# A change to a kernel

A Trainium2 kernel in raw Bass. Each change is traced through the code before it is run; then its result is given, and at the end why.

## The inputs

From the reference program:

~~~python
D_MODEL = 1024
BATCH = 1
SEQ = 512
DEPTH = 1
N_META = 16
BLOCK = 128
N_PAD = BLOCK - N_META
HG_HEADS = 4
HG_DK = 128
HG_DV = 128
HG_WIDTH = HG_HEADS * HG_DK
AT_QHEADS = 8
AT_KVHEADS = 2
AT_GROUP = AT_QHEADS // AT_KVHEADS
AT_HDIM = 64
AT_WIDTH = AT_QHEADS * AT_HDIM
AT_KV_WIDTH = AT_KVHEADS * AT_HDIM
WINDOW = 128
IN_COLS = 4 * HG_WIDTH + AT_WIDTH + 2 * AT_KV_WIDTH + 2 * D_MODEL
PK_HEADS = 8
N_KEYS = 128
N_EXPERTS = N_KEYS * N_KEYS
D_QUERY = 256
D_HALF = D_QUERY // 2
TOPK = 16
TOK_BLOCK = 256
EPS = 1e-6
kernel_name = "hybrid_hgrn2_swa_sink_peer_block"
_drawn_inputs = setup_inputs
def setup_inputs(seed: int = 0) -> dict:
    key = jax.random.key(seed)
    ks = jax.random.split(key, 17)
    f32 = jnp.float32
    nrm = lambda k, shape, s: jax.random.normal(k, shape, f32) * s
    return {
        "x": nrm(ks[0], (BATCH, SEQ, D_MODEL), 1.0),
        "meta_tokens": nrm(ks[1], (N_META, D_MODEL), 1.0),
        "mix_norm_g": 1.0 + nrm(ks[2], (DEPTH, D_MODEL), 0.02),
        "w_in": nrm(ks[3], (DEPTH, D_MODEL, IN_COLS), D_MODEL ** -0.5),
        "b_gate": nrm(ks[4], (DEPTH, 2 * D_MODEL), 0.02),
        "hg_lb_logits": nrm(ks[5], (DEPTH + 1, HG_WIDTH), 0.1),
        "hg_norm_g": 1.0 + nrm(ks[6], (DEPTH, HG_HEADS * HG_DV), 0.02),
        "attn_sinks": nrm(ks[7], (DEPTH, AT_QHEADS), 0.5),
        "w_branch_hg": nrm(ks[8], (DEPTH, HG_HEADS * HG_DV, D_MODEL), (HG_HEADS * HG_DV) ** -0.5),
        "w_branch_attn": nrm(ks[9], (DEPTH, AT_WIDTH, D_MODEL), AT_WIDTH ** -0.5),
        "w_out": nrm(ks[10], (DEPTH, D_MODEL, D_MODEL), D_MODEL ** -0.5),
        "ffn_norm_g": 1.0 + nrm(ks[11], (DEPTH, D_MODEL), 0.02),
        "peer_w_q": nrm(ks[12], (DEPTH, D_MODEL, PK_HEADS * D_QUERY), D_MODEL ** -0.5),
        "peer_subkeys": nrm(ks[13], (DEPTH, PK_HEADS, 2, N_KEYS, D_HALF), D_HALF ** -0.5),
        "peer_u": nrm(ks[14], (DEPTH, N_EXPERTS, D_MODEL), D_MODEL ** -0.5),
        "peer_v": nrm(ks[15], (DEPTH, N_EXPERTS, D_MODEL), 0.5),
        "final_norm_g": 1.0 + nrm(ks[16], (D_MODEL,), 0.02),
    }
def setup_inputs(seed=0):
    import zlib
    import numpy as np
    out = dict(_drawn_inputs(seed))
    spreads = {}
    factors = {'b_gate': 4.14, 'hg_norm_g': 2.715, 'attn_sinks': 61.629, 'final_norm_g': 8.19}
    for name, (base, spread) in spreads.items():
        noise = np.random.default_rng([zlib.crc32(name.encode()), seed]).standard_normal(out[name].shape)
        drawn = base * np.exp(spread * noise) if base else spread * noise
        out[name] = __import__('jax').numpy.asarray(drawn.astype(out[name].dtype))
    for name, factor in factors.items():
        out[name] = (out[name] * factor).astype(out[name].dtype)
    return out
~~~

## The kernel

This version passes the check below. Parts that the changes do not touch are left out, as marked.

~~~python
from contextlib import ExitStack
import concourse.bass as bass
from concourse import mybir
F32 = mybir.dt.float32
F32R = mybir.dt.float32r
U32 = mybir.dt.uint32
BF16 = mybir.dt.bfloat16
ALU = mybir.AluOpType
ACT = mybir.ActivationFunctionType
AX_X = mybir.AxisListType.X
P = 128
D = 1024
DC = D // P
TOK = 512
TT = TOK // P
META = 16
LEN = META + TOK
# ... lines 18 to 21 left out
NCH = TOK // CH
# ... lines 23 to 31 left out
NK = 128
# ... lines 33 to 35 left out
CAND = sum(PAIRS)
LOWEST = -3.0e38
Z_META = 10
Z_REST = 12
N_Z = Z_META + Z_REST
N_GATE = 16
T_GATE = N_Z
T_BRANCH = T_GATE + N_GATE
T_OUT = T_BRANCH + DC
T_KEYS = T_OUT + DC
T_WQ = T_KEYS + 2
N_TILES = T_WQ + RS
HELD = (5, 6, 7)
DENSE = TOK - P
DTILES = TT - 1
GRP = 4
NGRP = NK // GRP
GT = 32
NPIECE = DENSE // GT
BATCH = 8
PB = GT // BATCH
EXTRA = GT
XP = EXTRA // GT
UCOLS = DENSE - EXTRA
UP = UCOLS // GT
QUAD = P // GT
PIECES = [*range(XP, NPIECE), *range(XP)]
NBATCH = DENSE // BATCH
NMAIN = UCOLS // BATCH
XBATCH = NBATCH - NMAIN
FILL = (5, 5, 6)
GROUP = len(FILL)
U_TOP = 20
LAG = 56
# ... lines 70 to 75 stand in the diff
SUMS_POS, SUMS_I, SUMS_J = U_TOP - 6, U_TOP - 5, U_TOP - 3
U_BY_POOL = LAG - 4
G_FIRST = 12
ITEMS = 2 * P
SLOTS = 4
ITEMS_FIRST = SLOTS
DOTS = 32
FIN_LOAD = NK - 13
FIN_AT = NK - 4
GATES_TURN = 24
GATES_HG = 24
GATES_MID = 8
GATES_AT = 256
HEADS = TT * AQ // 2
HD_AT = 2
TURNED = 12
SPAN = LEN // 2
XSUM_AT = 4
SQUARES_FIRST = 6
SCAN_AT = 9
WARM = (9, 0, 2, 0)
PER = P // CH
assert GATES_TURN + TT * GATES_HG + GATES_MID + GATES_AT == N_GATE * 3 * DC
EARLY = 2 * P
SPLIT = (("hi", "hi"), ("hi", "lo"), ("lo", "hi"))
def need(eng, semaphore, value):
    if not (isinstance(value, int) and value <= 0):
        eng.wait_ge(semaphore, value)
def gates_before(n):
    return GATES_TURN + TT * GATES_HG + GATES_MID + min(GATES_AT, GATES_AT * 2 * n // (2 * HEADS + 1))
def gate_blocks_done(first, last):
    return range(first // (3 * DC), last // (3 * DC))
def items_before(m):
    paired = ITEMS_FIRST + (45 * min(m, NPAIR) + 15) // 16
    return min(ITEMS, paired + max(m - NPAIR, 0))
def extra_before(batch):
    return min(EXTRA, 4 * batch // 5)
def batch_tokens(batch):
    return (EXTRA + batch * BATCH) % DENSE
# ... lines 115 to 125 left out
def build(nc, xT, x, params, sinks, ffn_g, final_g, wstream, uT, u, v, gates_dram, acc_dram, out):
    ctx = ExitStack()
    with ctx:
# ... lines 129 to 155 left out
        zr = at("zr", [P, Z_REST, TOK], F32, Z + Z_META * LEN * 4)
        f_z, v_z, ak_z, av_z = zm[:, 0:4], zm[:, 4:8], zm[:, 8], zm[:, 9]
        q_z, og_z, aq_z = zr[:, 0:4], zr[:, 4:8], zr[:, 8:12]
        gates = at("gates", [P, N_GATE, TOK], F32, G0)
# ... lines 160 to 165 left out
        qi = at("qi", [P, HH, TOK], F32, E + 8448)
# ... lines 167 to 184 left out
        o_hg = at("o_hg", [P, HH, TOK], F32, B)
        osig = at("osig", [P, HH, TOK], F32, B + 8192)
        ohg = {k: at("ohg" + k, [P, HH, TOK], F32R, Z + i * 8192) for i, k in enumerate(("hi", "lo"))}
        oat = {k: at("oat" + k, [P, 4, TOK], F32R, E + i * 8192) for i, k in enumerate(("hi", "lo"))}
        m = {k: at("m" + k, [P, DC, TOK], F32R, A + i * 16384) for i, k in enumerate(("hi", "lo"))}
        mtmp = at("mtmp", [P, 2, 2, TOK], F32, B)
# ... lines 191 to 196 left out
        hT = {k: at("hT" + k, [P, DC, TOK], F32R, G0 + i * 16384) for i, k in enumerate(("hi", "lo"))}
        keyparts = at("keyparts", [P, 2, RS, NK], F32R, E + 16384)
        keys = {"hi": keyparts[:, 0], "lo": keyparts[:, 1]}
        halfscore = at("halfscore", [P, 2, TT, 2, NK], F32, 60416 + 8 * UCOLS * 4)
        q2 = {k: at("q2" + k, [P, 2, TOK], F32R, A + i * 4096) for i, k in enumerate(("hi", "lo"))}
# ... lines 202 to 222 left out
        dots = at("dots", [P, P], F32, C + 3968)
        pick_w = at("pick_w", [P, P], F32, C + 4480)
        col_g = at("col_g", [P, DENSE], F32, C + 4992)
        hot_w = at("hot_w", [P, 2, 2, BATCH // 2, NK, 2], BF16, 52224)
        hot_l = at("hot_l", [P, 2, 2, BATCH // 2, NK, 2], BF16, E + 4096)
        lanes = at("lanes", [P, NK, 2], BF16, C + 1536)
        ident_w = at("ident_w", [P, P], BF16, C + 2560)
        tab_ji = at("tab_ji", [P, 2, TT - 1, P], BF16, E + 10240)
        tab_g = at("tab_g", [P, 3, TT - 1, P], BF16, E + 4096)
        tab_x = at("tab_x", [EXTRA, 3, P], BF16, C + 4992)
        piece = [at("piece0", [P, NK, GT], F32, 35840), at("piece1", [P, NK, GT], F32, E + 16384)]
        uraw = at("uraw", [P, 2, D], F32, RING)
        uw = {k: at("uw" + k, [P, 2, D], F32R, RING + 8192 + i * 8192) for i, k in enumerate(("hi", "lo"))}
        act0 = at("act0", [P, 19, UCOLS], F32, 60416)
        act1 = at("act1", [P, 19, UCOLS], F32, A)
        act2 = at("act2", [P, 9, UCOLS], F32, Z + Z_META * LEN * 4 + 12288)
        act3 = [at(f"act3_{i}", [P, UCOLS], F32, o) for i, o in enumerate((C + 6528, E + 12288, E + 14848, 58880))]
        act4 = at("act4", [P, 2 * DC, TOK], F32, G0)
        gidx_x = at("gidx_x", [P, EXTRA], U32, C + 7936)
        dots_x = at("dots_x", [P, EXTRA], F32, C + 8064)
        pick_x = at("pick_x", [P, P], F32, E + 13696)
        ynat_x = at("ynat_x", [P, XP, D], F32, 60416 + 16 * UCOLS * 4)
        vraw = at("vraw", [P, 2, D], F32, E + 4096)
        vw = {k: at("vw" + k, [P, 2, D], F32R, 35840 + i * 8192) for i, k in enumerate(("hi", "lo"))}
        act_w = {k: at("aw" + k, [P, 2, DENSE], F32R, 52224 + i * 3072) for i, k in enumerate(("hi", "lo"))}
        gmat = at("gmat", [P, 2, NPIECE, GRP, GT], F32, E + 16384)
        prod = at("prod", [P, 2, DENSE], F32, E + 28672)
        rows = [at(f"rows{s}", [P, D], F32, E + o) for s, o in enumerate((32768, 45056, 36864, 40960))]
        fin_o = at("fin_o", [P, TT, D], F32, G0)
        fin_g = at("fin_g", [P, D], F32, G0 + 16384)
        fin_sq = at("fin_sq", [P, D], F32, G0 + 20480)
        def tokens_in_pieces(t):
            return t.rearrange("p (c t) -> p c t", t=GT)
        stores = [tokens_in_pieces(act0[:, i]) for i in range(16)] + [tokens_in_pieces(act2[:, i]) for i in range(9)]
        ACC_STORES = range(16, 25)
        ACC_BACK = (NK - 12, NK - 10, NK - 8)
        stores += [tokens_in_pieces(act3[0][:])]
        stores += [act4[:, 0:UP, i * GT:(i + 1) * GT] for i in range((P + EXTRA) // GT)]
        HOLE_STORES = range(26, len(stores))
        stores += [tokens_in_pieces(act1[:, i]) for i in range(19)] + [tokens_in_pieces(act3[1][:])]
        stores += [tokens_in_pieces(act0[:, i]) for i in range(16, 19)]
        stores += [tokens_in_pieces(act3[i][:]) for i in (2, 3)]
        assert len(stores) == LAG
        def stored_act(n):
            return stores[n % LAG]
        ps = ctx.enter_context(nc.psum_tensor("ps", [P, 8, 512], F32))
        vec, poo = sem("vec"), sem("poo")
        names = """g_first avm_ok akx_ok ones_ok par_in sink_in acc_in fin_in consts early_in early_in1 early_hi early_lo xsq_ok xadd_ok xsum_ok sd_ok rstd_ok z_copied gate_copied yhi_ok y_ok w_hi w_lo w_used z_out
            gate_out lb_exp lb_max f_sig og_sig hg_ok tr_mm tr_out_v tr_out_s upd_mm state_ok wsc_mm within_ok
            o_mm o_sum osd_ok on_ok ot_mm gate_sig ohg_f ohg_hi ohg_ok asc_mm amax aexp anorm atr_mm atr_out apv_mm
            oat_hi oat_ok br_f m_hi m_ok acc_mm ffn_in acc_ok ss_ok ysd_ok ynat_ok ht_mm ht_hi ht_ok q_hi q_ok s_mm s_out s_half
            s_used tops_ok topf_ok step_ok cand_ok soft soft_exp gate_ok pos_ok posb_mm isteps_ok jsteps_ok isum_mm jsum_mm ei_ok ej_ok gidx_ok
            ei_mm gate_mm ej_mm lanes_ok ti_ok tj_ok tg_ok hot_ok g_mm g_out
            ynx_in gx_ok wx_gelu wx_ok wx_mm acc_out acc_back u_hi u_lo v_hi v_lo u_mm gelu_ok prod_ok aw_hi aw_ok v_mm o2_mm o2_out item_ok dots_gelu dots_ok
            fss_ok fsd_ok fin_ok stored"""
        S = {n: sem(n) for n in names.split()}
        w_in, g_store, u_in, v_in, gm_in = ([sem(f"{n}{k}") for k in range(2)] for n in ("w_in", "g_store", "u_in", "v_in", "gm_in"))
        row_in = [sem(f"row_in{s}") for s in range(SLOTS)]
        xt_in = [sem(f"xt_in{c}") for c in range(DC)]
        block = ctx.enter_context(nc.Block())
        words = [ps[:, bank, :].bitcast(BF16) for bank in (2, 3)]
        ji_words, hm_words = (words[k][:, 0:2 * DENSE].rearrange("p (a t) -> p a t", a=2) for k in range(2))
        def lo_words(first, last):
            return words[0][:, 2 * DENSE + first:2 * DENSE + last] if last <= 2 * P else \
                words[1][:, 2 * DENSE + first - 2 * P:2 * DENSE + last - 2 * P]
        def step_of(c, a):
            n = (c * TOP + a) % (2 * TOP - 2)
            return steps[0][:, n] if n < 14 else steps[1][:, n - 14] if n < 22 else steps[2][:, n - 22]
        def grid(t):
            return t.rearrange("p (t h k) -> p t h k", t=TT, h=RH)
        def key_step(c, a):
            return step_f[:].rearrange("p t (h c) a -> p t h c a", c=2)[:, :, :, c, a:a + 1].to_broadcast([P, TT, RH, TOP])
        @block.sync
        def _(sp):
            sp.dma_start(raw[:, 0, 0:EARLY], wstream[0, :, 0:EARLY]).then_inc(S["early_in"], 16)
            sp.dma_start(xt[:, 0, :], xT[:, 0, :]).then_inc(xt_in[0], 16)
            sp.dma_start(raw[:, 1, 0:EARLY], wstream[1, :, 0:EARLY]).then_inc(S["early_in1"], 16)
            sp.dma_start(xt[:, 1, :], xT[:, 1, :]).then_inc(xt_in[1], 16)
            sp.dma_start(raw[:, 0, EARLY:D], wstream[0, :, EARLY:D]).then_inc(w_in[0], 16)
            sp.dma_start(xt[:, 2, :], xT[:, 2, :]).then_inc(xt_in[2], 16)
            sp.dma_start(raw[:, 1, EARLY:D], wstream[1, :, EARLY:D]).then_inc(w_in[1], 16)
            for c in range(3, DC):
                sp.dma_start(xt[:, c, :], xT[:, c, :]).then_inc(xt_in[c], 16)
            sp.dma_start(sink[:], sinks.to_broadcast([P, AQ])).then_inc(S["sink_in"], 16)
            with sp.Fori(1, N_TILES // 2, 1) as it:
                for k in range(2):
                    sp.wait_ge(S["w_lo"], it * 2 + (k - 1))
                    sp.dma_start(raw[:, k, :], wstream[bass.ds(it * 2 + k, 1)].rearrange("o p d -> p (o d)")
                                 ).then_inc(w_in[k], 16)
            def load_u(n, block=None):
                sp.dma_start(uraw[:, n % 2, :], uT[n] if block is None else block).then_inc(u_in[n % 2], 16)
            for k in range(2):
                sp.wait_ge(S["w_lo"], N_TILES - 1 + k)
                load_u(k)
            with sp.Fori(1, U_TOP // 2 + 1, 1) as it:
                for k in range(2):
                    sp.wait_ge(S["u_lo"], it * 2 + (k - 1))
                    load_u(k, uT[bass.ds(it * 2 + k, 1)].rearrange("o p d -> p (o d)"))
            def next_u(n):
                sp.wait_ge(S["u_lo"], n - 1)
                load_u(n)
            def next_v(m):
                need(sp, S["v_lo"], m - 1)
                sp.dma_start(vraw[:, m % 2, :], v[m * P:(m + 1) * P]).then_inc(v_in[m % 2], 16)
            def next_gates(g, half):
                need(sp, S["prod_ok"], (g - 1) * GRP)
                own = slice(half * NPIECE // 2, (half + 1) * NPIECE // 2)
                sp.dma_start(gmat[:, g % 2, own].rearrange("p c i t -> p (c i t)"),
                             gates_dram[g, :, own.start * GRP * GT:own.stop * GRP * GT]).then_inc(gm_in[g % 2], 16)
            for n in range(U_TOP + 2, LAG - 2):
                next_u(n)
            sp.wait_ge(S["g_mm"], DENSE // 4)
            next_v(0)
            next_u(LAG - 2)
            sp.wait_ge(g_store[0], 16 * NPIECE // 2)
            sp.wait_ge(g_store[1], 16 * (NPIECE // 2 - 1))
            sp.wait_ge(S["g_first"], 16)
            next_gates(0, 0)
            next_gates(0, 1)
            next_u(LAG - 1)
            next_v(1)
            next_u(LAG)
            next_u(LAG + 1)
            sp.wait_ge(g_store[1], 16 * NPIECE // 2)
            next_gates(1, 0)
            next_gates(1, 1)
            next_v(2)
            next_v(3)
            next_u(LAG + 2)
            next_u(LAG + 3)
            for m in range(NK):
                if LAG + m + 4 < NK:
                    next_u(LAG + m + 4)
                if m + 4 < NK:
                    next_v(m + 4)
                for half in range(2):
                    if (m + 2) % GRP == (GRP - 1 + 2 * half) % GRP and (m + 2 - 2 * half) // GRP + 2 in range(2, NGRP):
                        next_gates((m + 2 - 2 * half) // GRP + 2, half)
                if m in ACC_BACK:
                    tt = 1 + ACC_BACK.index(m)
                    if tt == 1:
                        sp.wait_ge(S["acc_out"], 16)
                        sp.wait_ge(S["prod_ok"], LAG + ACC_STORES[-1] + 1)
                    sp.dma_start(acc[:, tt, :], acc_dram[:, tt - 1, :]).then_inc(S["acc_back"], 16)
                if m == FIN_LOAD:
                    sp.wait_ge(S["u_mm"], NK)
                    sp.wait_ge(S["prod_ok"], LAG + HOLE_STORES[-1] + 1)
                    sp.dma_start(fin_g[:], final_g.to_broadcast([P, D])).then_inc(S["fin_in"], 16)
            for tt in range(TT - 1):
                sp.wait_ge(S["fin_ok"], tt + 1)
                sp.dma_start(out[tt * P:(tt + 1) * P, :], fin_o[:, tt, :]).then_inc(S["stored"], 16)
            for n in range(2):
                half = slice(n * 512, (n + 1) * 512)
                sp.wait_ge(S["fin_ok"], TT + n)
                sp.dma_start(out[(TT - 1) * P:TT * P, half], fin_o[:, TT - 1, half]).then_inc(S["stored"], 16)
            sp.wait_ge(S["stored"], 16 * (TT + 1))
        @block.gpsimd
        def _(pool):
            chain = Chain(pool, poo)
            pool.memset(ones[:], 1.0).then_inc(S["ones_ok"], 1)
            pool.memset(eps[:], EPS)
            pool.iota(iota[:], [[1, P]], base=0, channel_multiplier=0, allow_small_or_imprecise_dtypes=True)
            pool.memset(ident[:], 0.0)
            pool.memset(bandmask[:], 0.0)
            pool.memset(within[:], 0.0)
            chain.done(pool.memset(chunkmask[:], 1.0))
            chain.done(pool.affine_select(out=ident[:], in_=ident[:], compare_op=ALU.not_equal, fill=1.0,
                                          base=0, pattern=[[-1, P]], channel_multiplier=1))
            chain.done(pool.affine_select(out=bandmask[:, 0:P], in_=bandmask[:, 0:P], compare_op=ALU.is_gt,
                                          fill=HIDDEN, base=0, pattern=[[1, P]], channel_multiplier=-1))
            chain.done(pool.affine_select(out=bandmask[:, P:BAND], in_=bandmask[:, P:BAND], compare_op=ALU.is_ge,
                                          fill=HIDDEN, base=0, pattern=[[-1, P]], channel_multiplier=1))
            for r in range(P // CH):
                band = chunkmask[r * CH:(r + 1) * CH, :]
                chain.done(pool.affine_select(out=band, in_=band, compare_op=ALU.is_ge, fill=0.0,
                                              base=0, pattern=[[1, CH]], channel_multiplier=-1))
            pool.sem_inc(S["consts"], 1)
            def split_lo(n, k, dst):
                pool.wait_ge(S["w_hi"], n + 1)
                pool.tensor_tensor(dst["lo"], raw[:, k, :], dst["hi"].bitcast(F32), ALU.subtract).then_inc(S["w_lo"], 1)
            def slot(k):
                return {part: w[part][:, k, :] for part in w}
            pool.wait_ge(S["w_lo"], 3)
            def scale_blocks(first, last, dst, shift, copied, ok):
                with pool.Fori(first // 2, last // 2, 1) as it:
# ... lines 408 to 442 left out
            def u_split(n):
                pool.wait_ge(S["u_hi"], n + 1)
                pool.tensor_tensor(uw["lo"][:, n % 2, :], uraw[:, n % 2, :], uw["hi"][:, n % 2, :].bitcast(F32),
# ... lines 446 to 455 left out
            for n in range(2, U_TOP + 1):
                if n == U_TOP - 1:
# ... lines 458 to 460 left out
                if n == U_TOP:
# ... lines 462 to 469 left out
                if n in (6, 7):
                    own = slice((n - 6) * TT // 2, (n - 5) * TT // 2)
# ... lines 472 to 474 left out
            def gather(q):
                n = EXTRA + q
# ... lines 477 to 481 left out
            for f in range(U_BY_POOL - U_TOP - 1):
                u_split(U_TOP + 1 + f)
                while ahead < EXTRA and ahead - SLOTS < extra_before(min(NMAIN, f // 2 * GROUP + f % 2 + 1)):
                    gather_x(ahead)
                    ahead += 1
                if f == U_FILL - 1:
# ... lines 488 to 490 left out
            assert ahead == EXTRA
            pool.wait_ge(S["u_hi"], LAG + 2)
# ... lines 493 to 503 left out
        def turned_hT(part, n):
            return hT[part][:, n % 2 * 4:(n % 2 + 1) * 4, n // 2 * P:(n // 2 + 1) * P]
        @block.scalar
        def _(act):
# ... lines 508 to 554 left out
            def z_tiles(first, last, dst, shift, meta):
                with act.Fori(first // 2, last // 2, 1) as it:
# ... lines 557 to 577 left out
            for tt in range(TT):
# ... lines 579 to 583 left out
                own = slice(tt * PER, (tt + 1) * PER)
# ... lines 585 to 665 left out
            for g in range(QUAD):
                act.dma_start(ynat_x[g * GT:(g + 1) * GT, 0, :], ynat[0:GT, 1, :]).then_inc(S["ynx_in"], 16)
            split_hi(T_WQ + 1, 1)
            mean_square(3)
            turned_hi(2)
            turned_hi(3)
            act.wait_ge(S["acc_ok"], 2 * TT)
            act.wait_ge(S["ynat_ok"], TT)
            act.dma_start(acc_dram, acc[:, 1:TT, :]).then_inc(S["acc_out"], 16)
            def u_split(n, k):
                act.wait_ge(u_in[k], (n - k) * 8 + 16)
                need(act, S["u_mm"], n - 1)
                act.activation(uw["hi"][:, k, :], uraw[:, k, :], ACT.Copy).then_inc(S["u_hi"], 1)
            for n in range(RS + 1):
                if n == RS:
                    act.wait_ge(S["w_used"], T_KEYS + RS)
                    u_split(1, 1)
                if n < RS:
                    act.wait_ge(S["w_used"], T_KEYS + n + 1)
                    need(act, S["s_mm"], n - 1)
                    act.activation(q2["hi"][:, n % 2, :], ps[:, n % 2, :], ACT.Copy).then_inc(S["q_hi"], 1)
                    if T_WQ + n + 2 < N_TILES:
                        split_hi(T_WQ + n + 2, n % 2)
                if n >= 1:
                    act.wait_ge(S["s_mm"], n)
                    need(act, S["s_out"], n - 2)
                    bank = 2 + (n - 1) % 2 * 2
                    act.activation(halfscore[:, (n - 1) % 2].rearrange("p (b t) a n -> p b (t a n)", b=2), ps[:, bank:bank + 2, :],
                                   ACT.Copy).then_inc(S["s_half"], 1)
                if n == RS - 2:
                    u_split(0, 0)
            def gelu(n):
                act.wait_ge(S["u_mm"], n + 1)
                if n == ACC_STORES[0]:
                    act.wait_ge(S["acc_out"], 16)
                if n == LAG - 1:
# ... lines 702 to 708 stand in the diff
                act.wait_ge(S["fss_ok"], tt + 1)
                act.activation(rowstat[:, 1, tt:tt + 1], rowstat[:, 0, tt:tt + 1], ACT.Sqrt, bias=eps[:],
                               scale=1.0 / D).then_inc(S["fsd_ok"], 1)
            def v_split(m):
                act.wait_ge(v_in[m % 2], m // 2 * 16 + 16)
                need(act, S["v_mm"], m - 1)
                act.activation(vw["hi"][:, m % 2, :], vraw[:, m % 2, :], ACT.Copy).then_inc(S["v_hi"], 1)
            def weight_hi(m):
                act.wait_ge(S["prod_ok"], m + 1)
                need(act, S["v_mm"], m - 1)
                act.activation(act_w["hi"][:, m % 2, :], prod[:, m % 2, :], ACT.Copy).then_inc(S["aw_hi"], 1)
            for n in range(U_TOP):
                if n == 2:
                    act.wait_ge(S["tops_ok"], RS)
                    act.activation(top_f[:], top_i[:], ACT.Copy).then_inc(S["topf_ok"], 1)
                if n == 13:
                    act.wait_ge(S["soft"], 1)
                    act.activation(gate[:], gate[:], ACT.Exp).then_inc(S["soft_exp"], 1)
                if n == SUMS_I:
                    act.wait_ge(S["isum_mm"], 1)
                    act.activation(ei[:], grid(ps[:, 6, :]), ACT.Copy).then_inc(S["ei_ok"], 1)
                    act.activation(tab_ji[:, 1], ps[:, 6, P:TOK].rearrange("p (t k) -> p t k", k=P), ACT.Copy).then_inc(S["ti_ok"], 1)
                    act.wait_ge(S["gate_ok"], 1)
                    act.activation(tab_g[:, 0], gate[:, 1:TT].rearrange("p t h k -> p t (h k)"), ACT.Copy).then_inc(S["tg_ok"], 1)
                if n == SUMS_J:
                    act.wait_ge(S["jsum_mm"], 1)
                    act.activation(ej[:], grid(ps[:, 7, :]), ACT.Copy).then_inc(S["ej_ok"], 1)
                    act.activation(tab_ji[:, 0], ps[:, 7, P:TOK].rearrange("p (t k) -> p t k", k=P), ACT.Copy).then_inc(S["tj_ok"], 1)
                if n < U_TOP - 1:
                    u_split(n + 2, n % 2)
                    gelu(n)
            def gates_out(batch):
                o, s = batch // PB, batch % PB
                c = PIECES[o]
# ... lines 743 to 750 left out
                if s == PB - 1:
                    act.wait_ge(S["g_out"], (o + 1) * 2 * PB)
                    there = gates_dram[:, :, c * GRP * GT:(c + 1) * GRP * GT].rearrange("g j r -> j g r")
                    here = piece[o % 2][:].rearrange("p (g i) t -> p g (i t)", i=GRP)
                    first = 0
                    if o == NPIECE - 1:
                        first = G_FIRST
                        act.dma_start(there[:, 0:first], here[:, 0:first]).then_inc(S["g_first"], 16)
                    act.dma_start(there[:, first:NGRP], here[:, first:NGRP]).then_inc(g_store[o % 2], 16)
            for batch in range(NMAIN):
                group, s = divmod(batch, GROUP)
                if s != 1:
                    n = U_TOP + 2 * group + s // 2
                    u_split(n + 1, (n + 1) % 2)
                    gelu(n - 1)
                if batch == NMAIN - 3:
                    act.wait_ge(S["item_ok"], EXTRA)
                    for g in range(QUAD):
                        ins = act.activation(pick_x[0:GT, g * GT:(g + 1) * GT], dots_x[g * GT:(g + 1) * GT, 0:GT], ACT.Gelu)
                    ins.then_inc(S["wx_gelu"], 1)
                gates_out(batch)
            for n in range(U_TOP + U_FILL - 1, LAG):
                if n == LAG - 3:
# ... lines 774 to 777 left out
                f = n - (U_TOP + U_FILL - 1)
                for batch in range(min(NMAIN + 2 * f, NBATCH), min(NMAIN + 2 * f + 2, NBATCH)):
                    gates_out(batch)
                if n == LAG - 2:
# ... lines 782 to 785 left out
            for vb in range(NK):
                n = LAG + vb
# ... lines 788 to 794 left out
                if vb - 1 in summed:
                    c = summed.index(vb - 1)
                    act.wait_ge(S["item_ok"], EXTRA + DOTS * (c + 1))
                    act.activation(dots[:, c * DOTS:(c + 1) * DOTS], dots[:, c * DOTS:(c + 1) * DOTS], ACT.Gelu
                                     ).then_inc(S["dots_gelu"], 1)
                if vb == FIN_AT:
                    act.wait_ge(S["item_ok"], EXTRA + ITEMS)
# ... lines 802 to 809 left out
        def _(dve):
# ... lines 811 to 858 left out
            for n in range(2):
                own = slice(n * HH // 2, (n + 1) * HH // 2)
# ... lines 861 to 889 left out
            for s in range(2):
                kv = slice(s * HD, (s + 1) * HD)
# ... lines 892 to 902 left out
            def natural(tt):
                own = slice(tt * PER, (tt + 1) * PER)
# ... lines 905 to 910 left out
            def gated(tt):
                own = slice(tt * P, (tt + 1) * P)
# ... lines 913 to 917 left out
            for c in range(NCH):
                if c * CH % P == 0:
# ... lines 920 to 922 left out
                    for r in range(PER):
                        own = slice(r * CH, (r + 1) * CH)
# ... lines 925 to 928 left out
                if c < NCH - 1:
# ... lines 930 to 932 left out
                    for h in range(HH):
                        head = slice(h * P, (h + 1) * P)
# ... lines 935 to 968 left out
            def attention_lo(tt):
                own = slice(tt * P, (tt + 1) * P)
# ... lines 971 to 1118 left out
            tile1 = lambda t, g: t[0:GT, 1].rearrange("p h k -> p (h k)")[:, g * GT:(g + 1) * GT]
            for g in range(QUAD):
                ins = dve.scalar_tensor_tensor(out=gidx_x[g * GT:(g + 1) * GT, 0:GT], in0=tile1(ei, g), scalar=float(NK),
# ... lines 1122 to 1125 left out
            def u_split(n):
                dve.wait_ge(S["u_hi"], n + 1)
                dve.tensor_tensor(uw["lo"][:, n % 2, :], uraw[:, n % 2, :], uw["hi"][:, n % 2, :].bitcast(F32),
# ... lines 1129 to 1133 left out
            def weigh(m):
# ... lines 1135 to 1139 left out
                dve.wait_ge(S["gelu_ok"], m + 1)
                need(dve, S["aw_ok"], m - 1)
                own = tokens_in_pieces(prod[:, m % 2, :])
                dve.tensor_copy(own[:, 0:XP], gmat[:, g % 2, 0:XP, m % GRP, :])
                dve.tensor_tensor(own[:, XP:NPIECE], stored_act(m), gmat[:, g % 2, XP:NPIECE, m % GRP, :],
                                  ALU.mult).then_inc(S["prod_ok"], 1)
# ... lines 1146 to 1154 left out
            def item(q):
                n, k = EXTRA + q, q % P
# ... lines 1157 to 1168 left out
            def scaled(tt):
# ... lines 1170 to 1173 left out
                for own in [slice(0, D)] if tt < TT - 1 else [slice(0, 512), slice(512, D)]:
# ... lines 1175 to 1183 left out
            def hots(batch):
                s, first = batch % 2, batch_tokens(batch)
                own = slice(first, first + BATCH)
# ... lines 1187 to 1195 left out
                dve.tensor_tensor(at_j, at_j, over_rows(lo_words(first, first + BATCH)), ALU.mult).then_inc(S["hot_ok"], 1)
            dve.wait_ge(S["ynx_in"], 16 * QUAD)
            for batch in range(NMAIN):
# ... lines 1199 to 1201 left out
                if batch == NMAIN - 2:
                    dve.wait_ge(S["wx_gelu"], 1)
                    own = pick_x[0:GT, :]
                    chain.done(dve.tensor_tensor(own, own, gate[0:GT, 1].rearrange("p h k -> p (h k)"), ALU.mult))
# ... lines 1206 to 1212 left out
            u_split(LAG - 4)
            u_split(LAG - 3)
            u_split(LAG - 2)
# ... lines 1216 to 1218 left out
            u_split(LAG - 1)
            u_split(LAG)
            weight_lo(0)
            u_split(LAG + 1)
# ... lines 1223 to 1226 left out
            for vb in range(NK):
                first, last = items_before(vb), items_before(vb + 1)
                middle = (first + last) // 2 if vb < NPAIR else first
                if LAG + vb + 2 < NK:
                    u_split(LAG + vb + 2)
                for q in range(first, middle):
# ... lines 1233 to 1240 left out
                if vb - 2 in summed:
                    c = summed.index(vb - 2)
                    own = slice(c * DOTS, (c + 1) * DOTS)
# ... lines 1244 to 1258 left out
        def _(pe):
            def three(dst, lhs, rhs, first, last):
                for i, (a, b) in enumerate(SPLIT):
                    ins = pe.matmul(dst, lhs[a], rhs[b], start=first and i == 0, stop=last and i == 2)
                return ins
            def parts(t, *index):
                return {k: t[k].__getitem__((slice(None),) + index) for k in t}
            def project(k, rhs, dst):
                for c in range(DC):
                    own = parts(rhs, c, slice(META, LEN)) if rhs is y else parts(rhs, c)
                    ins = three(dst, parts(w, k, slice(c * P, (c + 1) * P)), own, c == 0, c == DC - 1)
                return ins
            halves = [slice(b * SPAN, (b + 1) * SPAN) for b in range(2)]
# ... lines 1272 to 1326 left out
            def gate_products(first, last):
                for i in range(first, last):
# ... lines 1329 to 1337 left out
            for n in range(TURNED):
# ... lines 1339 to 1341 left out
                tile = lambda tt: slice(META + tt * P, META + (tt + 1) * P)
# ... lines 1343 to 1346 left out
                elif n < 10:
                    srcs = [kk[:, h, tile(n - 5) if n < 9 else slice(0, META)] for h in range(HH)]
# ... lines 1349 to 1359 left out
            def chunk(c):
                return slice(c * CH, (c + 1) * CH)
            def rows(c):
                return slice(c * CH % P, c * CH % P + CH)
            def update(tt):
                pe.wait_ge(S["state_ok"], tt * PER + 1)
                for h in range(HH):
                    head = slice(h * P, (h + 1) * P)
                    for r in range(PER if tt < TT - 1 else PER - 1):
                        own = slice(r * CH, (r + 1) * CH)
# ... lines 1370 to 1392 left out
            def turn_outputs(tt):
                pe.wait_ge(S["on_ok"], tt + 1)
                for r in range(PER):
                    own = slice(r * P, (r + 1) * P)
                    ins = pe.transpose(ps[:, tt % 2, own], o_nat[:, own], ident[:])
                ins.then_inc(S["ot_mm"], 1)
            for h in range(HH):
                head = slice(h * P, (h + 1) * P)
# ... lines 1401 to 1419 left out
            def scores(p):
                tt, c = p // 4, p % 4
                need(pe, S["amax"], p)
                halves = [slice(s * HD, (s + 1) * HD) for s in range(2)]
# ... lines 1424 to 1447 left out
            def values(p):
# ... lines 1449 to 1453 left out
                heads = [(s, slice(s * HD, (s + 1) * HD)) for s in range(2)]
# ... lines 1455 to 1473 left out
            for c in range(DC):
# ... lines 1475 to 1479 left out
                for side, src in enumerate((ohg, oat)):
                    if c == 0 and side == 1:
                        pe.wait_ge(S["oat_ok"], TT)
                    for q in range(4):
                        ins = three(ps[:, 2 * s + side, :], parts(w, s, slice((side * 4 + q) * P, (side * 4 + q + 1) * P)),
                                    parts(src, q), q == 0, q == 3)
# ... lines 1486 to 1488 left out
            def out_product(n, c, weights):
                return three(ps[:, n, :], parts(m, c, slice(n // 2 * P, (n // 2 + 1) * P)), weights, c == 0, c == DC - 1)
            for c in range(HELD[0]):
                pe.wait_ge(S["w_lo"], T_OUT + c + 1)
                pe.wait_ge(S["m_ok"], c + 1)
                for n in (4, 5, 6, 7, 0, 1, 2, 3) if c == 0 else range(2 * TT):
                    if c == 0 and n in (0, 2):
                        pe.wait_ge(S["br_f"], DC - 1 + n // 2)
                    ins = out_product(n, c, parts(w, c % 2, slice(n % 2 * 512, (n % 2 + 1) * 512)))
                ins.then_inc(S["w_used"], 1)
            def turn_ynat(tt):
                pe.wait_ge(S["ynat_ok"], tt + 1)
                for c in range(DC):
                    ins = pe.transpose(ps[:, 2 * tt + c // 4, c % 4 * P:(c % 4 + 1) * P],
                                       ynat[:, tt, c * P:(c + 1) * P], ident[:])
                    if c % 4 == 3:
                        ins.then_inc(S["ht_mm"], 1)
            for tt in range(TT):
                for n in (2 * tt, 2 * tt + 1):
                    for c in HELD:
                        if n == 0:
                            pe.wait_ge(S["w_lo"], T_OUT + c + 1)
                            pe.wait_ge(S["m_ok"], c + 1)
                        ins = out_product(n, c, parts(held[c], slice(n % 2 * 512, (n % 2 + 1) * 512)))
                    if n < 2 * TT - 1:
                        ins.then_inc(S["acc_mm"], 1)
                    else:
                        ins.then_inc(S["w_used"], len(HELD))
                if tt:
                    turn_ynat(tt - 1)
            def early_queries(n, half, chunks=range(DC)):
                own = slice(half * 2 * P, (half + 1) * 2 * P)
                for c in chunks:
                    ins = three(ps[:, n, own], parts(w, n, slice(c * P, (c + 1) * P)), parts(hT, c, own),
                                c == 0, c == DC - 1)
                return ins
            pe.wait_ge(S["w_lo"], T_WQ + 1)
            pe.wait_ge(S["ht_ok"], TT)
            early_queries(0, 0)
            pe.wait_ge(S["w_lo"], T_WQ + 2)
            early_queries(1, 0, range(0, DC // 2))
# ... lines 1530 to 1538 stand in the diff
            def u_block(n, k):
                u_ready(n)
                for c in range(DC):
                    ins = u_step(n, k, c)
                ins.then_inc(S["u_mm"], 1)
            for n in range(RS + 1):
                if n < 2:
                    early_queries(n, 1).then_inc(S["w_used"], 1)
                elif n < RS:
                    pe.wait_ge(S["w_lo"], T_WQ + n + 1)
                    need(pe, S["q_ok"], n - 1)
                    project(n % 2, hT, ps[:, n % 2, :]).then_inc(S["w_used"], 1)
                if n == RS:
                    u_block(0, 0)
                if n >= 1:
                    r = n - 1
                    pe.wait_ge(S["q_ok"], n)
                    need(pe, S["s_half"], r - 1)
                    for tt in range(TT):
                        bank, first, own = 2 + r % 2 * 2 + tt // 2, tt % 2 * 2 * NK, parts(q2, r % 2, slice(tt * P, (tt + 1) * P))
                        pe.matmul(ps[:, bank, first:first + 2 * NK].rearrange("p (a n) -> p a n", a=2), own["hi"],
                                  keyparts[:, :, r, :], start=True, stop=False)
                        ins = pe.matmul(ps[:, bank, first:first + NK], own["lo"], keys["hi"][:, r], start=False, stop=True)
                    ins.then_inc(S["s_mm"], 1)
            def added(bank, tiles):
                for i, t in enumerate(tiles):
                    ins = pe.matmul(ps[:, bank, :], identr[:], t, start=i == 0, stop=i == len(tiles) - 1)
                return ins
            def turned_picks(dst, tab):
                for tt in range(TT - 1):
                    ins = pe.transpose(dst[:, tt * P:(tt + 1) * P], tab[:, tt, :], ident_w[:])
                return ins
            for n in range(1, U_TOP):
                if n == SUMS_POS:
# ... lines 1573 to 1579 left out
                    added(7, [step_of(1, b) for b in range(TOP)]).then_inc(S["jsum_mm"], 1)
                    pe.wait_ge(S["ti_ok"], 1)
                    pe.wait_ge(S["lanes_ok"], 1)
                    turned_picks(ji_words[:, 1], tab_ji[:, 1]).then_inc(S["ei_mm"], 1)
                u_ready(n)
                for c in range(DC):
                    if n == SUMS_J and c == DC // 2:
                        pe.wait_ge(S["tj_ok"], 1)
                        turned_picks(ji_words[:, 0], tab_ji[:, 0]).then_inc(S["ej_mm"], 1)
                    if n == SUMS_J + 1 and c == 0:
                        pe.wait_ge(S["tg_ok"], 2)
                        for part in range(2):
                            turned_picks(hm_words[:, part], tab_g[:, part])
                        for tt in range(TT - 1):
                            ins = pe.transpose(lo_words(tt * P, (tt + 1) * P), tab_g[:, 2, tt, :], ident_w[:])
                        ins.then_inc(S["gate_mm"], 1)
                    ins = u_step(n, n % 2, c)
                ins.then_inc(S["u_mm"], 1)
            def gate_batch(batch, own):
                pe.wait_ge(S["hot_ok"], batch + 1)
                for q in range(2):
                    bank = 4 + own % 2 * 2 + q
                    need(pe, S["g_out"], 2 * batch + (q - 3))
                    s = own % 2
                    for t in range(4):
                        for i, part in enumerate((hot_w[:, s, 0], hot_w[:, s, 1], hot_l[:, s, 0])):
                            ins = pe.matmul(ps[:, bank, t * P:(t + 1) * P], part[:, q * 2 + t // 2, :, t % 2], hot_l[:, s, 1, q * 2 + t // 2, :, t % 2],
                                            start=i == 0, stop=i == 2)
                    ins.then_inc(S["g_mm"], 1)
            def gate_groups(it, first, last):
                for own in range(first * GROUP, last * GROUP):
                    group, s = divmod(own, GROUP)
                    gate_batch(it * (LOOPED * GROUP) + own, own)
                    for chunk_ in range(sum(FILL[:s]), sum(FILL[:s + 1])):
# ... lines 1614 to 1620 stand in the diff
            gate_groups(0, 0, LOOPED)
            with pe.Fori(1, NGROUP // LOOPED, 1) as it:
                gate_groups(it, 0, LOOPED)
            gate_groups(0, NGROUP // LOOPED * LOOPED, NGROUP)
            for batch in range(NMAIN - 2, NBATCH):
                n = U_TOP + U_FILL - 1 + (batch - (NMAIN - 2)) // 2
                if batch == NMAIN - 1:
                    pe.wait_ge(S["wx_ok"], 1)
                    pe.wait_ge(S["hot_ok"], NMAIN)
                    for part, dst in enumerate((hm_words[:, 0, 0:EXTRA], hm_words[:, 1, 0:EXTRA], lo_words(0, EXTRA))):
                        ins = pe.transpose(dst, tab_x[:, part, :], ident_w[0:EXTRA, 0:EXTRA])
                    ins.then_inc(S["wx_mm"], 1)
                gate_batch(batch, batch)
# ... lines 1634 to 1640 stand in the diff
                u_block(n, n % 2)
            pe.wait_ge(S["g_out"], DENSE // 4)
            def v_ready(m):
                pe.wait_ge(S["v_lo"], m + 1)
                pe.wait_ge(S["aw_ok"], m + 1)
            def v_bank(k, j, first, last):
                return three(ps[:, 2 + j, :], parts(act_w, k, slice(j // 2 * P, (j // 2 + 1) * P)),
                             parts(vw, k, slice(j % 2 * 512, (j % 2 + 1) * 512)), first, last)
            def v_block(m, k, first=False):
                v_ready(m)
                for j in range(2 * DTILES):
                    ins = v_bank(k, j, first, False)
                ins.then_inc(S["v_mm"], 1)
            for k in range(2):
                u_block(LAG + k, k)
                v_block(k, k, first=k == 0)
            with pe.Fori(1, NPAIR // 2, 1) as it:
                for k in range(2):
                    u_block(it * 2 + (LAG + k), k)
                    v_block(it * 2 + k, k)
            with pe.Fori(NPAIR // 2, NK // 2 - 1, 1) as it:
                for k in range(2):
                    v_block(it * 2 + k, k)
            v_ready(NK - 2)
            for k, tt in ((0, 1), (0, 2), (1, 1), (1, 2), (0, 3), (1, 3)):
                if (k, tt) == (1, 1):
                    v_ready(NK - 1)
                for j in (2 * tt - 2, 2 * tt - 1):
                    ins = v_bank(k, j, False, k == 1)
                    if k == 1:
                        ins.then_inc(S["o2_mm"], 1)
def kernel(x, meta_tokens, mix_norm_g, w_in, b_gate, hg_lb_logits, hg_norm_g, attn_sinks, w_branch_hg,
           w_branch_attn, w_out, ffn_norm_g, peer_w_q, peer_subkeys, peer_u, peer_v, final_norm_g):
# ... lines 1674 to 1697 left out
    assert wstream.shape == (N_TILES, P, D)
# ... lines 1699 to 1714 left out
    ins = [nc.dram_tensor(k, t.shape, F32, kind="ExternalInput").ap() for k, t in arrays.items()]
    gates_dram = nc.dram_tensor("gates_dram", [NGRP, P, NPIECE * GRP * GT], F32, kind="Internal").ap()
    acc_dram = nc.dram_tensor("acc_dram", [P, TT - 1, D], F32, kind="Internal").ap()
    out = nc.dram_tensor("out", (TOK, D), F32, kind="ExternalOutput").ap()
    build(nc, *ins, gates_dram, acc_dram, out)
    r = run_bass_kernel_spmd(nc, [arrays], core_ids=[0])
    return r.results[0]["out"].reshape(1, TOK, D)
~~~

## The check

Each version is built for the chip and then run in the instruction-level simulator with its race detector on. The run must end, and the outputs must be finite and agree with the reference within bounds. A version can fail by a data race, a semaphore race, a deadlock, NaN or inf, wrong values, a read of memory that it has not written, or a refusal by the build. The simulator fills memory that was never written with NaN and refuses most reads of bytes that still belong to an earlier tile.

## Change 1, to the kernel above

~~~diff
--- before.py
+++ after.py
@@ -70,6 +70,8 @@
 NGROUP = NMAIN // GROUP
 U_FILL = 2 * NGROUP + 1
 LOOPED = 4
+SPARE = 4
+U_WIDE = range(U_TOP, U_TOP + U_FILL + XBATCH // 2)
 U_AFTER = LAG - U_TOP - U_FILL
 NPAIR = NK - LAG
 assert NMAIN % GROUP == 2 and U_TOP % 2 == 0 and NPAIR % 2 == 0
@@ -702,7 +704,8 @@
                     act.wait_ge(S["g_mm"], DENSE // 4)
                 if n >= LAG:
                     act.wait_ge(S["prod_ok"], n - LAG + 1)
-                act.activation(stored_act(n), tokens_in_pieces(ps[:, n % 2, 0:UCOLS]), ACT.Gelu).then_inc(S["gelu_ok"], 1)
+                first = SPARE if n in U_WIDE else 0
+                act.activation(stored_act(n), tokens_in_pieces(ps[:, n % 2, first:first + UCOLS]), ACT.Gelu).then_inc(S["gelu_ok"], 1)
             def squares(tt):
                 act.activation(fin_sq[:], acc[:, tt, :], ACT.Square, accum_out=rowstat[:, 0, tt:tt + 1]).then_inc(S["fss_ok"], 1)
             def spread(tt):
@@ -1530,9 +1533,9 @@
             turn_ynat(TT - 1)
             early_queries(1, 0, range(DC // 2, DC))
             pe.wait_ge(S["ht_ok"], 2 * TT)
-            def u_step(n, k, c):
-                return three(ps[:, k, 0:UCOLS], parts(uw, k, slice(c * P, (c + 1) * P)), parts(hT, c, slice(P + EXTRA, TOK)),
-                             c == 0, c == DC - 1)
+            def u_step(n, k, c, spare=0):
+                return three(ps[:, k, 0:spare + UCOLS], parts(uw, k, slice(c * P, (c + 1) * P)),
+                             parts(hT, c, slice(P + EXTRA - spare, TOK)), c == 0, c == DC - 1)
             def u_ready(n):
                 pe.wait_ge(S["u_lo"], n + 1)
                 need(pe, S["gelu_ok"], n - 1)
@@ -1614,7 +1617,7 @@
                         k, c = divmod(chunk_, DC)
                         if c == 0:
                             u_ready(it * (2 * LOOPED) + (U_TOP + 2 * group + k))
-                        ins = u_step(None, k, c)
+                        ins = u_step(None, k, c, SPARE)
                         if c == DC - 1:
                             ins.then_inc(S["u_mm"], 1)
             pe.wait_ge(S["gidx_ok"], 1)
@@ -1634,7 +1637,7 @@
                 if batch % 2 == 0:
                     u_ready(n)
                 for c in range(batch % 2 * 4, batch % 2 * 4 + 4):
-                    ins = u_step(None, n % 2, c)
+                    ins = u_step(None, n % 2, c, SPARE)
                 if batch % 2:
                     ins.then_inc(S["u_mm"], 1)
             for n in range(U_TOP + U_FILL + XBATCH // 2, LAG):
~~~

### Trace

1. Hunks in the diff's order.
   - Hunk 1 adds `SPARE = 4` and `U_WIDE = range(U_TOP, U_TOP + U_FILL + XBATCH // 2)`.
   - Hunk 2 (ACT, `gelu`) reads `ps[:, n % 2, first:first + UCOLS]`, with `first` 4 for wide blocks and 0 otherwise. Banks 0 and 1; it increments `gelu_ok`.
   - Hunk 3 (PE, `u_step`) writes `ps[:, k, 0:spare + UCOLS]` and reads `hT` columns `P + EXTRA - spare` to `TOK`.
   - Hunk 4 passes `SPARE` in `gate_groups`.
   - Hunk 5 passes `SPARE` in the batch loop after it. No semaphore changes anywhere.

2. Constants. DENSE = 384, EXTRA = 32, UCOLS = 352, UP = 11, NMAIN = 44, NBATCH = 48, XBATCH = 4. GROUP = 3, so NGROUP = 14 and U_FILL = 29. `U_WIDE` is range(20, 51), that is 20 to 50.

3. Do the PE's wide blocks match `U_WIDE`? `sum(FILL)` is 16 chunks, two blocks per group.
   - `gate_groups(0, 0, LOOPED)` makes blocks 20 to 27.
   - The Fori runs trips 1 and 2, with `it * (2 * LOOPED) + (U_TOP + 2 * group + k)`: 28 to 35, then 36 to 43.
   - `gate_groups(0, 12, 14)` makes 44 to 47.
   - Batches 42 to 47 make n = 48, 49, 50, two batches each.
   
   Blocks 51 to 55 and all later ones go through `u_block`, whose `u_step(n, k, c)` keeps spare = 0. Blocks 0 to 19 likewise. The two sets agree exactly, so each gelu reads with the shift that its block was written with.

4. Column mapping and legality. Wide: `hT` columns 156 to 511 are 356 columns, and the output is `ps[:, k, 0:356]`, the same count, below 512 and inside one 2 KiB bank. Gelu reads PSUM columns 4 to 355, which map to `hT` columns 160 to 511, the same tokens as before. The rearrange with t = 32 sees 352 = 11 × 32. The start byte is 16, aligned for fp32. The four extra output columns are discarded. Values that reach `stored_act(n)` are unchanged by the shift.

5. Does the wider output disturb another tenant of banks 0 and 1? The Trainium skill's PSUM page says that a first matmul clears the written bits of the whole bank in the quadrants it writes, whatever its width, so the clearing is as before. In this phase `gate_batch` uses `4 + own % 2 * 2 + q`, banks 4 to 7, and `words` lies in banks 2 and 3. Columns 352 to 355 of banks 0 and 1 have no printed second user here. Reuse of the bank is held by `need(pe, S["gelu_ok"], n - 1)`: block n + 2 starts after gelu(n). That closes it.

6. Now the moved read: `hT` columns 156 to 159. Who wrote them, and does anything else own them later? `early_queries` and `project` read all of `hT` for the queries, after `pe.wait_ge(S["ht_ok"], 2 * TT)`, so at block 20 the bytes hold the turned tokens. No unwritten read.

7. Other names over the same bytes. `hT` hi lies at `G0` and lo at `G0 + 16384`, each [P, 8, 512] fp32. `act4 = at("act4", [P, 2 * DC, TOK], F32, G0)` is [P, 16, 512] over the same 32 KiB: its rows 0 to 7 are hi chunks, rows 8 to 15 lo chunks, column for column. The stores then take
   `act4[:, 0:UP, i * GT:(i + 1) * GT] for i in range((P + EXTRA) // GT)`.
   (128 + 32) / 32 = 5, so i is 0 to 4 and the columns are 0 to 159. These are the "hole": the columns of `hT` that the u products did not read when the read began at 160. With spare = 4 the read begins at 156, inside slice i = 4, columns 128 to 159.

8. Which gelu writes that slice? `stores` begins with 16 + 9 = 25 entries (0 to 24), then `act3[0]` at 25, then the act4 slices at 26 to 30. This agrees with `HOLE_STORES = range(26, ...)`. So gelu(30) writes `act4[:, 0:11, 128:160]`: hi chunks 0 to 7 and lo chunks 0 to 2, columns 128 to 159. The overlap with the wide read is columns 156 to 159 of eleven of the sixteen chunks. Gelus 26 to 29 write columns 0 to 127 and do not touch it.

9. Is gelu(30) ordered against the PE reads around it?
   - Block 30 reads `hT` before its last matmul increments `u_mm`; gelu(30) does `act.wait_ge(S["u_mm"], n + 1)`, that is 31. Ordered.
   - Block 32 starts after `need(pe, S["gelu_ok"], n - 1)` with n = 32, value 31, which gelu(30) supplies. Ordered after.
   - Block 31 starts with `gelu_ok` ≥ 30, that is after gelu(29), and `u_lo` ≥ 32. Gelu(30) waits only for `u_mm` ≥ 31, which is the end of block 30.

10. Can some other wait order block 31 and gelu(30)? On ACT, with n = U_TOP + 2 * group + s // 2, the order at n = 30 is `u_split(31, 1)`, gelu(29); at n = 31 it is `u_split(32, 0)`, gelu(30). `u_split(32)` needs `u_mm` ≥ 31, again block 30 and not 31. `u_lo` ≥ 32 follows `u_hi` of block 31, made by `u_split(31)`, which is issued before gelu(30), so it does not put gelu(30) ahead of block 31. The gate batches between them wait on `hot_ok` and `g_out`. `gates_out` before gelu(30) has left-out lines, but its batches come from earlier or interleaved PE work; batch 15 (group 5, s = 0) is where gelu(29) is called, and batch 17 (s = 2) calls gelu(30) before `gates_out(17)`.

11. Could `gates_out(16)`, which precedes gelu(30) on ACT, imply the end of block 31? In group 5, PE fills chunks 0 to 4 after batch 15, 5 to 9 after batch 16, 10 to 15 after batch 17. Block 31 is chunks 8 to 15, so it begins after batch 16's gates and ends after batch 17's. Even a wait on batch 16's products cannot cover chunks 10 to 15. In the other direction, those six chunks follow `gate_batch(17)`, which needs `hot_ok` ≥ 18 and `g_out` ≥ 2 × 17 + q − 3, 31 or 32, batch 15's drains by that count; none of this comes after gelu(30) in the printed lines. Chunks 8 and 9 need even less.

12. So ACT's write of columns 156 to 159 and PE's read of them in block 31 have no order. The stray values would land only in PSUM columns 0 to 3, which no wide gelu reads, so the output would stay correct. The engines still access the same SBUF bytes, one writing, unordered. The Trainium skill's overview calls unsynchronised concurrent access to the same memory a real hazard, and the check runs a race detector.

13. Remaining places: blocks 32 to 50 read bytes gelu(30) wrote, finite and ordered by `gelu_ok`, discarded. No new wait means no new deadlock. `first` is local to `gelu`.

14. Weighing: counts, banks and values hold; the one fault is the overlap of the widened `hT` read with hole store 30, met at block 31 on every schedule, since no semaphore separates the pair. The forecast is a data race between gelu(30) on ACT and block 31's matmuls on PE.

Verdict before the run: it fails with a data race (chance of passing: 5 in 100).

### Result

The version read memory that it had not written, or went out of bounds.

~~~text
RuntimeError: Attempt to read data for sbuf tensor hThi_115 (id: 72) accessed memory that's potentially conflicting with
  - act4_164 (line 133, 
~~~

## Trying a fix

Steps 7, 8 and 12 found it: `hThi_115` is the widened read of `hT`, and `act4_164`, where the message is cut after line 133, is hole store 30. Ordering alone leaves columns 156 to 159 owned by `act4`, so that store must first be written after wide block 50.

~~~diff
--- before.py
+++ after.py
@@ -260,8 +260,11 @@
         ACC_BACK = (NK - 12, NK - 10, NK - 8)
         stores += [tokens_in_pieces(act3[0][:])]
-        stores += [act4[:, 0:UP, i * GT:(i + 1) * GT] for i in range((P + EXTRA) // GT)]
+        stores += [act4[:, 0:UP, i * GT:(i + 1) * GT] for i in range(P // GT)]
+        stores += [tokens_in_pieces(act1[:, i]) for i in range(19)]
+        stores += [tokens_in_pieces(act0[:, 16]), tokens_in_pieces(act3[1][:])]
+        assert len(stores) >= U_WIDE[-1]
+        stores += [act4[:, 0:UP, P:P + EXTRA]]
         HOLE_STORES = range(26, len(stores))
-        stores += [tokens_in_pieces(act1[:, i]) for i in range(19)] + [tokens_in_pieces(act3[1][:])]
-        stores += [tokens_in_pieces(act0[:, i]) for i in range(16, 19)]
+        stores += [tokens_in_pieces(act0[:, i]) for i in range(17, 19)]
         stores += [tokens_in_pieces(act3[i][:]) for i in (2, 3)]
         assert len(stores) == LAG
~~~

The slice moves to index 51, whose gelu waits for `u_mm` 52, after wide block 50. The list still has 56 entries, and the `fin_g` load now waits for product 108. `act0[:, 16]` moves to gelu 49, after ACT's wait for the extra items that likely read `ynat_x`. Each `act1` row is written one gelu earlier; a left-out tenant of region A could object, but a dependence that tight is unlikely. Passing is likely. Chance of passing: 85 in 100.

The patched version passed the check.

The run confirms that the refusal is gone once the last hole is entry 51; the patched version was not run on a chip. The patch cures the fault: every wide product stays, no wait is added, and only the `fin_g` load waits for a later product. The `act1` rows, each one gelu earlier, and `act0[:, 16]`, two gelus earlier, rested on guesses at left-out lines; the check found no fault with either move. The printed code shows no other place to mend.

## Why change 1 failed

The deciding rule is the check's own ban on reading bytes that now belong to another tile. Before the change the u products read `hT` from column 160, and the holes end at 159, so the two names never met. By the code only the checker objects. The stray values feed PSUM columns 0 to 3 alone, which no wide gelu reads and which the `start` of the next block in that bank overwrites. A chip was not run.

The trace in hindsight. Steps 7 and 8 found the exact bytes and the store. Step 13 went wrong: "blocks 32 to 50 read bytes gelu(30) wrote, finite and ordered by `gelu_ok`, discarded". The facts in that sentence hold; the error was to assume that order and unused values make such a read acceptable. The stated check refuses it whatever becomes of the result. The very wait `need(pe, S["gelu_ok"], n - 1)` makes a refusal certain by block 32.

Step 14 therefore called the overlap "the one fault", met "at block 31 on every schedule" as a race, and ranked an unordered pair above the certain refusal. The unordered pair of steps 9 to 12 does follow from the printed waits; no run shows whether the race detector would report it. The patched version does not have it, because the last hole is first written by gelu(51), which waits for `u_mm` ≥ 52, and blocks from 51 on are narrow.

Step 6 has a slip that does not change its conclusion: the half 0 calls of `early_queries`, which read columns 156 to 159, come before the wait for `2 * TT`, after `pe.wait_ge(S["ht_ok"], TT)`.

To carry over. When a read is widened over a buffer whose unread columns are reused under another name, find the first write under that name that covers the widened columns and compare it with the last wide read. Ordering the read after that write, or discarding the values, does not satisfy a checker that tracks which tensor owns the bytes.
